# A change to a kernel

A Trainium2 kernel in Tile. Each change is traced through the code before it is run; then its result is given, and at the end why.

## The inputs

From the reference program:

~~~python
D_MODEL = 1024
BATCH = 1
SEQ = 256
DEPTH = 1
DEC_BATCH = 1
DEC_SEQ = 2048
PAST_LEN = 512
GRID_W = 64
N_HEADS = 4
HEAD_DIM = 64
V_DIM = 2 * HEAD_DIM
ATTN_WIDTH = N_HEADS * V_DIM
QK_WIDTH = N_HEADS * 2 * HEAD_DIM
N_FOUR_GROUPS = 4
FOUR_GROUP = 128
FOUR_WIDTH = N_FOUR_GROUPS * FOUR_GROUP
PROJ_WIDTH = 2 * QK_WIDTH + ATTN_WIDTH + FOUR_WIDTH
MIX_WIDTH = ATTN_WIDTH + FOUR_WIDTH
D_FF = 4 * D_MODEL
ROPE_BASE = 10000.0
ROPE_AXIS_DIM = HEAD_DIM // 2
Q_BLOCK = 128
EPS = 1e-6
kernel_name = "hybrid_diffattn_fnet_prefix_dit_step"
_drawn_inputs = setup_inputs
def setup_inputs(seed: int = 0) -> dict:
    key = jax.random.key(seed)
    ks = jax.random.split(key, 24)
    f32 = jnp.float32
    nrm = lambda k, shape, s: (jax.random.normal(k, shape, f32) * s)
    return {
        'x_prompt': nrm(ks[0], (BATCH, SEQ, D_MODEL), 1.0),
        'x_sample': nrm(ks[1], (DEC_BATCH, DEC_SEQ, D_MODEL), 1.0),
        'c': nrm(ks[2], (DEC_BATCH, D_MODEL), 1.0),
        'cache_k': nrm(ks[3], (DEC_BATCH, DEPTH, PAST_LEN, N_HEADS, 2, HEAD_DIM), 1.0),
        'cache_v': nrm(ks[4], (DEC_BATCH, DEPTH, PAST_LEN, N_HEADS, V_DIM), 1.0),
        'c_ctx': nrm(ks[5], (D_MODEL,), 1.0),
        'w_mod': nrm(ks[6], (DEPTH, D_MODEL, 6 * D_MODEL), 0.5 * D_MODEL ** -0.5),
        'b_mod': nrm(ks[7], (DEPTH, 6 * D_MODEL), 0.02),
        'norm1_g': 1.0 + nrm(ks[8], (DEPTH, D_MODEL), 0.02),
        'w_in': nrm(ks[9], (DEPTH, D_MODEL, PROJ_WIDTH), D_MODEL ** -0.5),
        'q_norm_g': 1.0 + nrm(ks[10], (DEPTH, HEAD_DIM), 0.02),
        'k_norm_g': 1.0 + nrm(ks[11], (DEPTH, HEAD_DIM), 0.02),
        'lambda_q1': nrm(ks[12], (DEPTH, HEAD_DIM), 0.1),
        'lambda_k1': nrm(ks[13], (DEPTH, HEAD_DIM), 0.1),
        'lambda_q2': nrm(ks[14], (DEPTH, HEAD_DIM), 0.1),
        'lambda_k2': nrm(ks[15], (DEPTH, HEAD_DIM), 0.1),
        'subln_g': 1.0 + nrm(ks[16], (DEPTH, V_DIM), 0.02),
        'w_four': nrm(ks[17], (DEPTH, N_FOUR_GROUPS, FOUR_GROUP, FOUR_GROUP), FOUR_GROUP ** -0.5),
        'w_out': nrm(ks[18], (DEPTH, MIX_WIDTH, D_MODEL), MIX_WIDTH ** -0.5),
        'norm2_g': 1.0 + nrm(ks[19], (DEPTH, D_MODEL), 0.02),
        'w1': nrm(ks[20], (DEPTH, D_MODEL, D_FF), D_MODEL ** -0.5),
        'w2': nrm(ks[21], (DEPTH, D_FF, D_MODEL), D_FF ** -0.5),
    }
def setup_inputs(seed=0):
    import zlib
    import numpy as np
    out = dict(_drawn_inputs(seed))
    spreads = {}
    factors = {'cache_k': 4.783,
     'cache_v': 4.024,
     'norm1_g': 3.117,
     'q_norm_g': 8.0,
     'k_norm_g': 2.759,
     'lambda_q1': 8.0,
     'lambda_k1': 3.667,
     'lambda_q2': 64.0,
     'lambda_k2': 8.0,
     'subln_g': 23.943,
     'norm2_g': 6.17}
    for name, (base, spread) in spreads.items():
        noise = np.random.default_rng([zlib.crc32(name.encode()), seed]).standard_normal(out[name].shape)
        drawn = base * np.exp(spread * noise) if base else spread * noise
        out[name] = __import__('jax').numpy.asarray(drawn.astype(out[name].dtype))
    for name, factor in factors.items():
        out[name] = (out[name] * factor).astype(out[name].dtype)
    return out
~~~

## The kernel

This version passes the check below. Parts that the changes do not touch are left out, as marked.

~~~python
import math
from contextlib import ExitStack
import numpy as np
import concourse.bass as bass
import concourse.tile as tile
from concourse import mybir
from concourse.masks import make_identity
F32 = mybir.dt.float32
F32R = mybir.dt.float32r
AF = mybir.ActivationFunctionType
ALU = mybir.AluOpType
AX = mybir.AxisListType
PSUM = bass.MemoryType.PSUM
DRAM = bass.MemoryType.DRAM
P = 128
D = 1024
KD = D // P
NP = 256
NS = 2048
NT = NP + NS
# ... lines 21 to 23 left out
EPS = 1e-6
LAM_INIT = 0.8 - 0.6 * math.exp(-0.3 * 0)
GRID_W = 64
TSTEP, TPROMPT, AVS = 5.2, 1.3, 6
FULL = (4, 14)
def f32(ap):
    return ap.bitcast(F32)
def body(tc, a, out):
    nc = tc.nc
    ctx = ExitStack()
    with ctx:
        const = ctx.enter_context(tc.tile_pool(name="const", bufs=1))
        dram = ctx.enter_context(tc.tile_pool(name="dram", bufs=1, space=DRAM))
        def cst(name, shape, dt=F32):
            return const.tile(shape, dt, tag=name, name=name)
        def scratch(name, shape):
            return dram.tile(shape, F32, tag=name, name=name)
        fp, fs = scratch("fp", [NP, 512]), scratch("fs", [NS, 512])
        vs = scratch("vs", [NS, 512])
        NK = (PAST + NS, NP)
# ... lines 44 to 50 stand in the diff
        HB = NT // 2
        hop = [[scratch(f"hd{p}_{b}", [P, 4, 384]) for b in range(3)] for p in range(8)]
        t6d = [scratch(f"t6_{k}", [P, 512]) for k in range(16)]
        sop = [[scratch(f"sd{p}_{b}", [P, 16, 384]) for b in range(3)] for p in range(8)]
        ident = cst("ident", [P, P])
        make_identity(nc, ident)
        mhalf = cst("mhalf", [P, 16])
        nc.vector.memset(mhalf, -0.5)
        ones = cst("ones", [P, 1])
        nc.vector.memset(ones, 1.0)
        modc = cst("modc", [P, 48, 2])
        scale1 = cst("scale1", [P, KD, 2])
        scale2 = cst("scale2", [P, KD, 2])
        cols = cst("cols", [P, P])
        qg, kg = cst("qg", [P, P]), cst("kg", [P, P])
        nlam = cst("nlam", [P, 1])
        def pow_mhalf(dst, src, n):
            nc.gpsimd.tensor_tensor(dst, src, mhalf[:, :n], op=ALU.pow)
        def mm3(ps, lh, ll, rh, rl, first, last):
            nc.tensor.matmul(ps, lh, rh, start=first, stop=False)
            nc.tensor.matmul(ps, lh, rl, start=False, stop=False)
            nc.tensor.matmul(ps, ll, rh, start=False, stop=last)
        def setup_small(pool, pps):
            rows = pool.tile([P, P], F32, tag="t2", name="rows", bufs=6)
# ... lines 75 to 81 left out
            e = pool.tile([16, P], F32, tag="t2", name="e", bufs=6)
# ... lines 83 to 86 left out
            pr = pps.tile([P, P], F32, tag="pg", name="pr")
# ... lines 88 to 97 left out
            lq = pool.tile([P, 4, 64], F32, tag="t2", name="lq", bufs=6)
# ... lines 99 to 106 left out
        wmod = a["w_mod"][0].rearrange("(k p) n -> p k n", p=P)
        def mod_load(pool, gi):
            w = [pool.tile([P, 2, 512], F32, tag="st4", name=f"wm{gi}_{i}") for i in range(4)]
            for i in range(4):
                nc.sync.dma_start(w[i], wmod[:, 2 * i:2 * i + 2, gi * 512:gi * 512 + 512])
            return w
# ... lines 113 to 115 left out
        def mod_group(t2, pps, gi, w):
            pr = pps.tile([P, 512], F32, tag="pg", name=f"pr{gi}")
# ... lines 118 to 121 left out
            pm = pps.tile([P, 4, 2], F32, tag="pm", name=f"pm{gi}")
# ... lines 123 to 125 left out
        def mod_group_v(t2, pps, gi, w):
            pm = pps.tile([P, 4, 2], F32, tag="pm", name=f"pm{gi}")
# ... lines 128 to 138 left out
        def mk_scale(dst, c0, gcol):
            nc.vector.tensor_scalar_add(dst, modc[:, c0:c0 + KD, :], 1.0)
            nc.vector.tensor_mul(dst, dst, cols[:, gcol:gcol + KD].unsqueeze(2).to_broadcast([P, KD, 2]))
        def mk_gate(pps, dst, c0, s, halves=(0, 1)):
            for hf in halves:
                pg = pps.tile([P, 512], F32, tag="pg", name=f"pg{c0}_{s}_{hf}", bufs=1)
                for j in range(4):
                    col = modc[:, c0 + hf * 4 + j, s:s + 1]
                    nc.tensor.matmul(pg[:, j * P:(j + 1) * P], col.to_broadcast([P, P]), ident, start=True, stop=True)
                nc.scalar.copy(dst[:, hf * 512:hf * 512 + 512], pg)
        def norm(pool, xt, nm, dst=None):
            junk = pool.tile([P, D], mybir.dt.bfloat16, tag="nsq", name=f"nsq{nm}", bufs=1)
            ss = pool.tile([P, 1], F32, tag="nss", name=f"nss{nm}")
            nc.scalar.activation(junk, xt, AF.Square, accum_out=ss)
            nc.vector.tensor_scalar(ss, ss, 1.0 / D, EPS, op0=ALU.mult, op1=ALU.add)
            rs = pool.tile([P, 1], F32, tag="nrs", name=f"nrs{nm}")
            pow_mhalf(rs, ss, 1)
            nc.vector.tensor_scalar_mul(xt if dst is None else dst, xt, rs)
        def mod_T(pool, pps, xn, scale, shift0, s, nm, bufs=1):
            hT = pool.tile([P, KD, P], F32, tag="hT", name=f"hT{nm}", bufs=bufs)
            for b in range(2):
                pt = pps.tile([P, 4, P], F32, tag="pt", name=f"pt{nm}_{b}")
                for j in range(4):
                    k = b * 4 + j
                    nc.tensor.transpose(pt[:, j, :], xn[:, k * P:(k + 1) * P], ident)
                for j in range(4):
                    k = b * 4 + j
# ... lines 166 to 182 stand in the diff
                nc.sync.dma_start(X[i], (a["x_prompt"][0][i * P:i * P + P] if i < 2 else
                                         a["x_sample"][0][i * P - NP:i * P - NP + P]))
            def transposed(i):
                s = 1 if i < 2 else 0
                hT = mod_T(p1, pp, X.pop(i), scale1, 0, s, f"a{i}")
                hh = p1.tile([P, KD, P], F32R, tag="hh", name=f"hh{i}")
                hl = p1.tile([P, KD, P], F32R, tag="hl", name=f"hl{i}")
                nc.vector.tensor_copy(hh, hT)
                nc.vector.tensor_sub(hl, hT, f32(hh))
                HH[i] = hh, hl
            def proj(i, g):
                ps = pp.tile([P, 512], F32, tag="pj", name=f"pj{i}_{g}", bufs=4)
                hh, hl = HH[i]
# ... lines 196 to 225 stand in the diff
                                             gt[:, 0:64].unsqueeze(1).to_broadcast([P, 8, 64]))
                        if m == 1:
                            nc.sync.dma_start(out[2][i * P:i * P + P], o)
                    else:
                        tb = p1.tile([P, P], F32, tag="tb", name=f"tb{i}_{m}")
                        nc.vector.tensor_mul(tb, rp, gt)
                        nc.vector.tensor_mul(o.rearrange("p (g d) -> p g d", d=64),
                                             qn.rearrange("p (g d) -> p g d", d=64),
                                             tb[:, 0:64].unsqueeze(1).to_broadcast([P, 8, 64]))
                        t = t2(f"qt{i}_{m}")
                        tv = t.rearrange("p (g x h j) -> p x g h j", x=2, h=2, j=16)
                        qv = qn.rearrange("p (g x h j) -> p x g h j", x=2, h=2, j=16)
                        bv = tb[:, 64:128].rearrange("p (x h j) -> p x h j", h=2, j=16)
                        for x in range(2):
                            nc.vector.tensor_mul(tv[:, x], qv[:, x, :, ::-1, :],
# ... lines 241 to 247 stand in the diff
                    nc.tensor.transpose(pt[:, h, :], src[:, h * P:h * P + P], ident)
                hi, lo = t2r(f"{nm}h"), t2r(f"{nm}l")
                ptf = pt.rearrange("p h t -> p (h t)")
                nc.scalar.copy(hi, ptf)
                nc.vector.tensor_sub(lo, ptf, f32(hi))
                return [f32(x).rearrange("p (h t) -> p h t", h=H) for x in (hi, lo)]
            def k_store(s, kt, hl):
                for m in range(2):
# ... lines 256 to 275 stand in the diff
            def v_post(i):
                s = 1 if i < 2 else 0
                n = i if s else i - 2
                ps = PJ.pop((i, 2))
# ... lines 280 to 350 stand in the diff
                proj(i, 1)
                qk_T(i - 1)
                squares(i, 1)
                proj(i, 2)
                qk_post(i)
                v_post(i)
                proj(i, 3)
                f_post(i)
                if i % 2 and mg < 12:
# ... lines 360 to 406 stand in the diff
                    if d is None:
                        continue
                    py = pp.tile([P, 512], F32, tag="y", name="py")
# ... lines 410 to 513 stand in the diff
                    self.s, self.h, self.nm = s, h, f"{'sp'[s]}{h}"
                    self.nk = NK[s]
                    self.nkt, self.nbk = self.nk // P, (self.nk + 511) // 512
                    self.ng = (NS, NP)[s] // 256
                    self.tok0 = (NP, 0)[s] // P
                    self.hc = slice(h * P, h * P + P)
                def load_k(self):
                    self.KS = []
                    for m in range(2):
                        t = ak.tile([P, self.nk], F32R, tag=f"KS{m}_{self.s}", name=f"KS{m}{self.nm}")
                        nc.sync.dma_start(f32(t), kd[self.s][self.h, m])
                        self.KS.append(t)
                def load_v(self):
                    s, h = self.s, self.h
                    self.V = ak.tile([P, self.nkt, 2, P], F32R, tag=f"V_{s}", name=f"V{self.nm}")
                    nc.sync.dma_start(f32(self.V), vd[s][h])
                    self.vf = {}
                    if not s:
                        for kb in FULL:
                            t = ak.tile([P, 2, P], F32, tag=f"vf{kb}", name=f"vf{kb}{self.nm}")
# ... lines 534 to 536 left out
            class Group:
# ... lines 538 to 547 left out
                def fill(self, j, m, b):
                    if m == 0 and b == 0:
                        nm = f"{self.nm}_{j}"
                        self.mx[j] = at.tile([P, 2, 8], F32, tag="mx", name=f"mx{nm}", bufs=4)
                        self.sm[j] = at.tile([P, 2, 8], F32, tag="smx", name=f"sm{nm}", bufs=4)
# ... lines 553 to 563 left out
                def exp(self, j, m, b):
# ... lines 565 to 572 left out
                    else:
                        x = int(c0 >= PCUT)
                        if (j, x) not in self.p1:
                            self.p1[j, x] = at.tile([P, min(nk, (PCUT, 2560 - PCUT)[x])], F32, tag=f"P1{x}_{self.hd.s}", name=f"P1{nm}_{x}")
                        dst = self.p1[j, x][:, c0 - x * PCUT:c0 - x * PCUT + w]
                    nc.scalar.activation(dst, S, AF.Exp, bias=self.mx[j][:, m, 6:7], accum_out=self.sm[j][:, m, b:b + 1])
                def combine(self, j):
# ... lines 580 to 584 left out
                    for x in range(2):
                        lo, hi = (0, PCUT)[x], min(nk, (PCUT, 2560)[x])
# ... lines 587 to 592 left out
                def tr(self, kb):
                    pt = pS.tile([P, 4, P], F32, tag="pt", name=f"pt{self.nm}_{kb}", bufs=2)
# ... lines 595 to 609 left out
                        self.po = pS.tile([P, 512], F32, tag="po", name=f"po{self.nm}")
# ... lines 611 to 706 left out
        NF = DFF // P // 2
        ms1 = ctx.enter_context(tc.tile_pool(name="m_s1", bufs=2, side="right"))
        w1s = a["w1"][0].rearrange("(k p) f -> p k f", p=P)
        RAW, HR = {}, {}
# ... lines 711 to 714 left out
            t = ms1.tile([P, 512], F32, tag="raw", name=nm, bufs=8)
# ... lines 716 to 730 left out
        with ExitStack() as c4:
            wp = c4.enter_context(tc.tile_pool(name="o_w", bufs=1))
            t4 = c4.enter_context(tc.tile_pool(name="o_t", bufs=2))
# ... lines 734 to 740 left out
                w = t4.tile([P, D], F32, tag="wr", name=f"wo{k}", bufs=3)
# ... lines 742 to 757 left out
                pm = pp.tile([P, 4, P], F32, tag="pm", name=f"pmx{i}", bufs=1)
# ... lines 759 to 769 left out
                po = pp.tile([P, 512], F32, tag="po", name=f"po4_{i}_{hf}", bufs=3)
# ... lines 771 to 813 left out
        ms2 = ctx.enter_context(tc.tile_pool(name="m_s2", bufs=2, side="right", reuse_waits="tile"))
        OPB, AHEAD = 9, 6
# ... lines 816 to 818 left out
        def op(nm, shared=True):
            if shared:
                return [ms2.tile([P, 512], F32R, tag=f"op{x}", name=f"op{x}{nm}", bufs=OPB) for x in "hl"]
# ... lines 822 to 851 left out
            hi, lo = (pool.tile([P, 2, 384], F32R, tag=f"s{x}", name=f"s{x}{m}", bufs=bufs) for x in "hl")
# ... lines 853 to 863 left out
        with ExitStack() as c5:
            hp = c5.enter_context(tc.tile_pool(name="m_h", bufs=1, reuse_waits="tile"))
            t5 = c5.enter_context(tc.tile_pool(name="m_t", bufs=2, reuse_waits="tile"))
            pp = c5.enter_context(tc.tile_pool(name="m_p", bufs=2, space=PSUM))
            WO, HO, PSB, U, G = {}, {}, {}, {}, {}
# ... lines 869 to 911 left out
            def squares():
                for q, nm, z in SQ:
                    g = t5.tile([P, 384], F32, tag=f"g{nm}", name=f"g{nm}_{q}")
                    nc.scalar.activation(g, z, AF.Relu)
                    nc.scalar.activation(g, g, AF.Square)
                    G[q, nm] = g
                SQ.clear()
# ... lines 919 to 1013 left out
        with ExitStack() as c6:
            wk = own["wk"] = c6.enter_context(tc.tile_pool(name="y_w", bufs=2, reuse_waits="tile"))
            t6 = own["t6"] = c6.enter_context(tc.tile_pool(name="y_t", bufs=2, reuse_waits="tile"))
            pp = c6.enter_context(tc.tile_pool(name="y_p", bufs=2, space=PSUM, reuse_waits="tile"))
# ... lines 1018 to 1057 left out
            PREP, BLOCKS = {}, {6: 1, 5: 2, 7: 2, 4: 2}
# ... lines 1059 to 1072 left out
                        ps = [pp.tile([P, 512], F32, tag="ps", name=f"ps{i}_{b}_{j}", bufs=6) for j in range(3)]
# ... lines 1074 to 1156 left out
~~~

## The check

Each version is built for the chip and then run in the instruction-level simulator with its race detector on. The run must end, and the outputs must be finite and agree with the reference within bounds. A version can fail by a data race, a semaphore race, a deadlock, NaN or inf, wrong values, a read of memory that it has not written, or a refusal by the build. The simulator fills memory that was never written with NaN and refuses most reads of bytes that still belong to an earlier tile. Tile gives a tile its slot at its first write; tiles of one tag take their slots in the order in which the code first writes them, while other ready work may be reordered; a deadlock over slots is found when the kernel is built.

## Change 1, to the kernel above

~~~diff
--- before.py
+++ after.py
@@ -44,7 +44,6 @@
         kd = [scratch(f"kd{s}", [H, 2, P, NK[s]]) for s in range(2)]
         vd = [scratch(f"vd{s}", [H, P, NK[s] // P, 2, P]) for s in range(2)]
         qd = [scratch(f"qd{s}", [H, (NS, NP)[s] // 256, P, 2, 2, 256]) for s in range(2)]
-        fr = scratch("fr", [NS, 512])
         att = [scratch(f"att{i}", [P, 512]) for i in range(NT // P)]
         four = scratch("four", [512, NT])
         xnew = [scratch(f"xnew{i}", [P, D]) for i in range(NT // P)]
@@ -166,17 +165,26 @@
                     nc.scalar.activation(hT[:, k, :], pt[:, j, :], AF.Identity,
                                          bias=modc[:, shift0 + k, s:s + 1], scale=scale[:, k, s:s + 1])
             return hT
+        perm = ExitStack()
+        pj = perm.enter_context(tc.tile_pool(name="perm", bufs=1, side="right"))
+        jm, k0, kn = (pj.tile([P, P], F32, tag=x, name=x) for x in ("jm", "k0", "kn"))
+        for t in (jm, k0, kn):
+            nc.vector.memset(t, 0.0)
+        nc.vector.tensor_copy(jm[:, 1:P], ident[:, P - 1:0:-1])
+        nc.vector.tensor_copy(k0[:, 0:1], ident[:, 0:1])
+        nc.vector.tensor_scalar_mul(kn[:, 0:1], ident[:, 0:1], -1.0)
+        right = ExitStack()
+        wr = right.enter_context(tc.tile_pool(name="p1wr", bufs=1, side="right"))
         with ExitStack() as c1:
             p1 = c1.enter_context(tc.tile_pool(name="p1", bufs=2))
             wp = c1.enter_context(tc.tile_pool(name="p1w", bufs=1))
             pp = c1.enter_context(tc.tile_pool(name="p1p", bufs=2, space=PSUM))
             pps = c1.enter_context(tc.tile_pool(name="p0p", bufs=1, space=PSUM))
-            st = c1.enter_context(tc.tile_pool(name="p0s", bufs=4))
             N1 = NT // P
             def t2(nm):
                 return p1.tile([P, 512], F32, tag="t2", name=nm, bufs=6)
             def t2r(nm):
-                return p1.tile([P, 512], F32R, tag="t2r", name=nm, bufs=6)
+                return po.tile([P, 512], F32R, tag="t2r", name=nm, bufs=6)
             X, HH, PJ, RS, QK = {}, {}, {}, {}, {}
             def load(i):
                 X[i] = p1.tile([P, D], F32, tag="x", name=f"x{i}")
@@ -196,30 +204,36 @@
                 for k in range(KD):
                     mm3(ps, hh[:, k, :], hl[:, k, :], wh[g][k], wl[g][k], k == 0, k == KD - 1)
                 PJ[i, g] = ps
-            def squares(i, m):
+            def squares(i, m, single=False):
                 if m == 0:
                     RS[i] = (p1.tile([P, 16], F32, tag="qss", name=f"qss{i}"), p1.tile([P, 16], F32, tag="qrs", name=f"qrs{i}"))
                 ss, rs = RS[i]
                 sq = t2(f"sq{i}_{m}")
                 nc.scalar.activation(sq, PJ[i, m], AF.Square)
                 nc.vector.tensor_reduce(ss[:, m * 8:m * 8 + 8], sq.rearrange("p (g d) -> p g d", d=64), axis=AX.X, op=ALU.add)
-                if m == 1:
-                    nc.vector.tensor_scalar(ss, ss, 1.0 / 64, EPS, op0=ALU.mult, op1=ALU.add)
-                    pow_mhalf(rs, ss, 16)
-            def qk_post(i):
+                c = slice(m * 8, m * 8 + 8) if single else slice(0, 16)
+                if m == 1 or single:
+                    nc.vector.tensor_scalar(ss[:, c], ss[:, c], 1.0 / 64, EPS, op0=ALU.mult, op1=ALU.add)
+                    nc.gpsimd.tensor_tensor(rs[:, c], ss[:, c], mhalf[:, c], op=ALU.pow)
+            RP = {}
+            def rope_load(i):
+                if i >= 2:
+                    RP[i] = p1.tile([P, P], F32, tag="rp", name=f"rp{i}")
+                    nc.scalar.dma_start(RP[i], a["rope"][i * P - NP:i * P - NP + P])
+            def qk_post(i, ms=(0, 1)):
                 s = i < 2
-                if not s:
-                    rp = p1.tile([P, P], F32, tag="rp", name=f"rp{i}")
-                    nc.scalar.dma_start(rp, a["rope"][i * P - NP:i * P - NP + P])
-                rs = RS.pop(i)[1]
-                res = []
-                for m in range(2):
+                if ms[0] == 0:
+                    rope_load(i)
+                rp = RP.get(i)
+                rs = RS[i][1]
+                res = QK.setdefault(i, [])
+                for m in ms:
                     gt = (qg, kg)[m]
                     qn = t2(f"qn{i}_{m}")
                     nc.vector.tensor_mul(qn.rearrange("p (g d) -> p g d", d=64),
                                          PJ.pop((i, m)).rearrange("p (g d) -> p g d", d=64),
                                          rs[:, m * 8:m * 8 + 8].unsqueeze(2).to_broadcast([P, 8, 64]))
-                    o = p1.tile([P, 512], F32, tag="qo", name=f"qo{i}_{m}", bufs=2)
+                    o = po.tile([P, 512], F32, tag="qo", name=f"qo{i}_{m}", bufs=2)
                     if s:
                         nc.vector.tensor_mul(o.rearrange("p (g d) -> p g d", d=64),
                                              qn.rearrange("p (g d) -> p g d", d=64),
@@ -241,7 +255,6 @@
                                                  bv[:, x].unsqueeze(1).to_broadcast([P, 8, 2, 16]))
                         nc.vector.tensor_add(o, o, t)
                     res.append(o)
-                QK[i] = res
             def head_T(src, nm):
                 pt = pp.tile([P, 4, P], F32, tag="pt", name=f"pt{nm}")
                 for h in range(H):
@@ -256,20 +269,25 @@
                     for x in range(2):
                         nc.sync.dma_start(kd[s][:, m, x * 64:x * 64 + 64, kt * P:kt * P + P].rearrange("h p k -> p h k"),
                                           hl[x][m * 64:m * 64 + 64])
-            def qk_T(i):
+            def k_T(i):
                 s = 1 if i < 2 else 0
-                q, k = QK.pop(i)
                 n = i if s else i - 2
-                k_store(s, n if s else 4 + n, head_T(k, f"kT{i}"))
-                hl = head_T(q, f"qT{i}")
+                k_store(s, n if s else 4 + n, head_T(QK[i][1], f"kT{i}"))
+            def q_T(i):
+                s = 1 if i < 2 else 0
+                n = i if s else i - 2
+                hl = head_T(QK[i][0], f"qT{i}")
                 for m in range(2):
                     for x in range(2):
                         for d in range(2):
                             nc.sync.dma_start(qd[s][:, n // 2, d * 64:d * 64 + 64, x, m, n % 2 * P:n % 2 * P + P]
                                               .rearrange("h p k -> p h k"), hl[x][m * 64:m * 64 + 64])
-            def v_split(s, kt, src, hi_eng, nm):
+            def qk_T(i):
+                k_T(i)
+                q_T(i)
+            def v_split(s, kt, src, nm):
                 hi, lo = t2r(f"{nm}h"), t2r(f"{nm}l")
-                (nc.scalar.copy if hi_eng else nc.vector.tensor_copy)(hi, src)
+                nc.scalar.copy(hi, src)
                 nc.vector.tensor_sub(lo, src, f32(hi))
                 for x, t in enumerate((hi, lo)):
                     nc.sync.dma_start(vd[s][:, :, kt, x, :].rearrange("h p e -> p h e"), f32(t).rearrange("p (h e) -> p h e", h=H))
@@ -280,71 +298,76 @@
                 o = t2(f"vo{i}")
                 nc.scalar.copy(o, ps)
                 nc.sync.dma_start(out[3][n * P:n * P + P] if s else vs[n * P:n * P + P], o)
-                v_split(s, n if s else 4 + n, o, 0, f"v{i}")
+                v_split(s, n if s else 4 + n, o, f"v{i}")
             def f_post(i):
                 s = 1 if i < 2 else 0
                 n = i if s else i - 2
                 o = t2(f"fo{i}")
                 nc.scalar.copy(o, PJ.pop((i, 3)))
                 nc.sync.dma_start((fp if s else fs)[n * P:n * P + P], o)
-                if not s:
-                    r0 = n * P
-                    cnt = P - 1 if r0 == 0 else P
-                    lo = 1 if r0 == 0 else r0
-                    nc.scalar.dma_start(fr[NS - r0 - P + 1:NS - lo + 1].rearrange("r (b c) -> b r c", b=4),
-                                        fs[lo:lo + cnt][::-1].rearrange("r (b c) -> b r c", b=4))
-                    if r0 == 0:
-                        nc.scalar.dma_start(fr[0:1], fs[0:1])
             def cache_tile(c):
                 o = t2(f"ck{c}")
                 nc.scalar.dma_start(o, ck[c * P:c * P + P])
                 k_store(0, c, head_T(o, f"ckT{c}"))
                 o = t2(f"cv{c}")
                 nc.scalar.dma_start(o, cv[c * P:c * P + P])
-                v_split(0, c, o, 1, f"cv{c}")
+                v_split(0, c, o, f"cv{c}")
             ck = a["cache_k"][0, 0].rearrange("t h m d -> t (h m d)")
             cv = a["cache_v"][0, 0].rearrange("t h d -> t (h d)")
             setup_small(p1, pps)
             load(0)
             load(1)
-            for gi in (0, 1, 2, 3):
-                (mod_group, mod_group_v)[gi % 2](t2, pps, gi, mod_load(st, gi))
-            norm(p1, X[0], "a0")
-            mk_scale(scale1, 8, 80)
-            wh = [[wp.tile([P, 512], F32R, tag=f"wh{g}_{k}", name=f"wh{g}_{k}") for k in range(KD)] for g in range(4)]
-            wl = [[wp.tile([P, 512], F32R, tag=f"wl{g}_{k}", name=f"wl{g}_{k}") for k in range(KD)] for g in range(4)]
+            wh, wl = ([[(wp if g == 2 else wr).tile([P, 512], F32R, tag=f"w{x}{g}_{k}", name=f"w{x}{g}_{k}") for k in range(KD)]
+                       for g in (0, 1, 2, 3)] for x in "hl")
             wsrc = a["w_in"][0].rearrange("(k p) n -> p k n", p=P)
-            transposed(0)
-            for g in range(4):
-                for kk in range(4):
-                    w = st.tile([P, 2, 512], F32, tag="st4", name=f"win{g}_{kk}")
-                    nc.sync.dma_start(w, wsrc[:, 2 * kk:2 * kk + 2, g * 512:g * 512 + 512])
-                    for j in range(2):
-                        k = kk * 2 + j
-                        nc.scalar.copy(wh[g][k], w[:, j, :])
-                        (nc.vector if k % 3 else nc.gpsimd).tensor_sub(wl[g][k], w[:, j, :], f32(wh[g][k]))
-                proj(0, g)
-                if g == 0:
-                    norm(p1, X[1], "a1")
-                    transposed(1)
-                    load(2)
-                if g < 2:
-                    squares(0, g)
-                if g == 2:
-                    qk_post(0)
-                    v_post(0)
-                if g == 3:
-                    f_post(0)
-            wm = None
-            for i in range(1, N1):
+            with tc.tile_pool(name="p0r", bufs=3, side="right") as rows:
+                def row(src, nm):
+                    w = rows.tile([P, 2048], F32, tag="row", name=nm)
+                    nc.sync.dma_start(w, src)
+                    return w
+                pr = [pp.tile([P, 512], F32, tag="pj", name=f"pr{gi}", bufs=4) for gi in range(4)]
+                for k in range(KD):
+                    w = row(wmod[:, k, 0:2048], f"wm{k}")
+                    for gi in range(4):
+                        nc.tensor.matmul(pr[gi][0:2, :], cols[:, k:k + 9:8], w[:, gi * 512:gi * 512 + 512], start=(k == 0), stop=(k == KD - 1))
+                pm = pps.tile([P, 16, 2], F32, tag="pg", name="pm16")
+                for gi in range(4):
+                    r = t2(f"mr{gi}")
+                    (nc.vector.tensor_copy if gi % 2 else nc.scalar.copy)(r[0:2, :], pr[gi][0:2, :])
+                    for j in range(4):
+                        nc.tensor.transpose(pm[:, gi * 4 + j, :], r[0:2, j * P:(j + 1) * P], ident[0:2, 0:2])
+                nc.vector.tensor_add(modc[:, 0:16, :], pm, cols[:, 32:48].unsqueeze(2).to_broadcast([P, 16, 2]))
+                mk_scale(scale1, 8, 80)
+                norm(p1, X[0], "a0")
+                transposed(0)
+                norm(p1, X[1], "a1")
+                PJ.update({(0, g): pp.tile([P, 512], F32, tag="pj", name=f"pj0_{g}", bufs=4) for g in range(4)})
+                for k in range(KD):
+                    w = row(wsrc[:, k, :], f"win{k}")
+                    for g in range(4):
+                        c = slice(g * 512, g * 512 + 512)
+                        nc.scalar.copy(wh[g][k], w[:, c])
+                        (nc.gpsimd if g == 3 else nc.vector).tensor_sub(wl[g][k], w[:, c], f32(wh[g][k]))
+                    for g in range(4):
+                        mm3(PJ[0, g], HH[0][0][:, k, :], HH[0][1][:, k, :], wh[g][k], wl[g][k], k == 0, k == KD - 1)
+                    if k == 4:
+                        transposed(1)
+                        load(2)
+            po = c1.enter_context(tc.tile_pool(name="p1o", bufs=2, reuse_waits="tile"))
+            squares(0, 0)
+            squares(0, 1)
+            qk_post(0)
+            v_post(0)
+            f_post(0)
+            wm, LAST = None, N1 - 1
+            for i in range(1, LAST):
                 mg = 3 + (i + 1) // 2
                 if i % 2 and mg < 12:
-                    wm = mod_load(st, mg)
+                    wm = mod_load(po, mg)
                 if i + 1 < N1:
                     norm(p1, X[i + 1], f"a{i + 1}")
                 proj(i, 0)
-                if i + 1 < N1:
-                    transposed(i + 1)
+                transposed(i + 1)
                 if i + 2 < N1:
                     load(i + 2)
                 squares(i, 0)
@@ -360,47 +383,85 @@
                     mod_group_v(t2, pps, mg, wm)
                 if i in (4, 6, 8, 10):
                     cache_tile((i - 4) // 2)
-            qk_T(N1 - 1)
             mk_scale(scale2, 32, 88)
-        with ExitStack() as c2:
-            fw = c2.enter_context(tc.tile_pool(name="f_w", bufs=1))
-            ft = c2.enter_context(tc.tile_pool(name="f_t", bufs=2))
-            pp = c2.enter_context(tc.tile_pool(name="f_p", bufs=2, space=PSUM))
-            def pair(tag, nm, bufs, w=512):
-                return [ft.tile([P, 512], F32R, tag=tag, name=f"{nm}{x}", bufs=bufs)[:, :w] for x in "hl"]
-            def split(src, nm):
-                hi, lo = pair("src", nm, 20)
-                nc.scalar.copy(hi, src)
-                nc.vector.tensor_sub(lo, src, f32(hi))
-                return hi, lo
-            def load_dft(nm, n, w):
-                res = []
-                for t in range(n // P):
-                    m = ft.tile([P, 512], F32, tag="dft", name=f"{nm}{t}", bufs=3)
-                    nc.scalar.dma_start(m[:, :w], a[nm][t * P:t * P + P])
-                    hi, lo = pair("mat", f"{nm}{t}", 20, w)
+            V = nc.vector
+            with tc.manual_schedule():
+                proj(LAST, 3)
+                qk_T(LAST - 1)
+                f_post(LAST)
+                proj(LAST, 0)
+                squares(LAST, 0, True)
+                proj(LAST, 1)
+                squares(LAST, 1, True)
+                right.close()
+                fa = right.enter_context(tc.tile_pool(name="f_a", bufs=2, side="right", reuse_waits="tile"))
+                def ft32(pool, tag, nm, bufs):
+                    return pool.tile([P, 512], F32, tag=tag, name=nm, bufs=bufs)
+                def split(src, nm, pool, tag, bufs):
+                    hi, lo = (ft32(pool, tag, f"{nm}{x}", bufs).bitcast(F32R) for x in "hl")
+                    nc.scalar.copy(hi, src)
+                    V.tensor_sub(lo, src, f32(hi))
+                    return hi, lo
+                def dft(nm, t, w, pool, tag, bufs, raw, nraw, rpool=None):
+                    m = ft32(rpool or pool, raw, f"{nm}{t}", nraw)
+                    nc.sync.dma_start(m[:, :w], a[nm][t * P:t * P + P])
+                    hi, lo = (pool.tile([P, w], F32R, tag=tag, name=f"{nm}{t}{x}", bufs=bufs) for x in "hl")
                     nc.scalar.copy(hi, m[:, :w])
                     nc.gpsimd.tensor_sub(lo, m[:, :w], f32(hi))
-                    res.append((hi, lo))
-                return res
-            c128 = fw.tile([P, P], F32, tag="c128", name="c128")
-            s128 = fw.tile([P, P], F32, tag="s128", name="s128")
-            nc.scalar.dma_start(c128, a["c128"])
-            nc.scalar.dma_start(s128, a["s128"])
+                    return hi, lo
+                FA, FB, DS, SS = {}, {}, {}, {}
+                def f_load(t):
+                    FA[t] = ft32(fa, "fa", f"fa{t}", 8)
+                    nc.sync.dma_start(FA[t], fs[t * P:t * P + P])
+                    FB[t] = ft32(fa, "fb", f"fb{t}", 4)
+                    nc.sync.dma_start(FB[t], fs[t * P + 1024:t * P + 1152])
+                def f_fold(t):
+                    SS[t] = ft32(fa, "ss", f"ss{t}", 8)
+                    V.tensor_add(SS[t], FA[t], FB[t])
+                    V.tensor_sub(FA[t], FA[t], FB[t])
+                    DS[t] = FA[t]
+                def rev(d, T, t, pool, tag, **kw):
+                    ps = pool.tile([P, 512], F32, tag=tag, name=f"rev{T}_{t}", **kw)
+                    nc.tensor.matmul(ps, jm, d[2 * T - 1 - t], start=True, stop=False)
+                    nc.tensor.matmul(ps, kn if t == 0 else k0, d[(2 * T - t) % (2 * T)], start=False, stop=True)
+                    return ps
+                def even_odd(d, T, t, ps, e, o):
+                    V.tensor_sub(e, d[t], ps)
+                    V.tensor_add(o, d[t], ps)
+                    if t == 0:
+                        V.tensor_copy(o[0:1, :], d[T][0:1, :])
+                co, so = [], []
+                for t in range(4):
+                    f_load(t)
+                    f_fold(t)
+                proj(LAST, 2)
+                qk_post(LAST, (0,))
+                for t in range(4, 8):
+                    f_load(t)
+                    f_fold(t)
+                    if t == 5:
+                        v_post(LAST)
+                for t in range(4):
+                    co.append(dft("c2048", t, 512, fa, "mat", 16, "fb", 4))
+                qk_post(LAST, (1,))
+                q_T(LAST)
+                def src_pair(d, T, t, ps):
+                    e, o = (ft32(fa, "fb", f"{x}{T}_{t}", 4) for x in "eo")
+                    even_odd(d, T, t, ps, e, o)
+                    return e, o
+                E, O, LATE = {}, {}, {}
+                for t in range(2):
+                    e, LATE[t] = src_pair(DS, 4, t, rev(DS, 4, t, pp, "pt"))
+                    E[t] = split(e, f"E{t}", fa, "src", 12)
+                for t in range(2):
+                    O[t] = split(LATE[t], f"O{t}_", fa, "src", 12)
+                k_T(LAST)
+        with ExitStack() as c2:
+            fw = c2.enter_context(tc.tile_pool(name="f_w", bufs=1, reuse_waits="tile"))
+            ft = c2.enter_context(tc.tile_pool(name="f_t", bufs=2, reuse_waits="tile"))
+            pp = c2.enter_context(tc.tile_pool(name="f_p", bufs=2, space=PSUM, reuse_waits="tile"))
+            ys = [fw.tile([P, NS], F32, tag=f"ys{g}", name=f"ys{g}") for g in range(4)]
             cw = []
-            for g in range(4):
-                w = ft.tile([P, P], F32, tag="wf", name=f"wf{g}")
-                nc.scalar.dma_start(w, a["w_four"][0, g])
-                pw = pp.tile([P, 512], F32, tag="mx", name=f"pw{g}")
-                nc.tensor.matmul(pw[:, 0:P], c128, w, start=True, stop=True)
-                nc.tensor.matmul(pw[:, P:2 * P], s128, w, start=True, stop=True)
-                r = fw.tile([P, 3, P], F32R, tag=f"cwh{g}", name=f"cwh{g}")
-                l = fw.tile([P, 3, P], F32R, tag=f"cwl{g}", name=f"cwl{g}")
-                nc.scalar.copy(r[:, 0:2, :], pw[:, 0:2 * P].rearrange("p (t c) -> p t c", t=2))
-                nc.vector.tensor_sub(l[:, 0:2, :], pw[:, 0:2 * P].rearrange("p (t c) -> p t c", t=2), f32(r[:, 0:2, :]))
-                nc.vector.tensor_scalar_mul(r[:, 2, :], f32(r[:, 1, :]), -1.0)
-                nc.vector.tensor_scalar_mul(l[:, 2, :], f32(l[:, 1, :]), -1.0)
-                cw.append((r, l))
             def yT(dst, g, A, B, w, mirror_dst=None):
                 r, l = cw[g]
                 for d, si in ((dst, 2), (mirror_dst, 1)):
@@ -410,104 +471,131 @@
                     mm3(py[:, :w], r[:, 0, :], l[:, 0, :], A[0][:, :w], A[1][:, :w], True, False)
                     mm3(py[:, :w], r[:, si, :], l[:, si, :], B[0][:, :w], B[1][:, :w], False, True)
                     nc.scalar.copy(d, py[:, :w])
-            def ab(g, src, mats, w, nm):
-                res = []
-                for q in range(len(src)):
-                    pa = pp.tile([P, 512], F32, tag="ab", name=f"pab{nm}{g}_{q}")
-                    n = len(src[q])
-                    for t in range(n):
-                        mm3(pa[:, :w], src[q][t][0][:, g * P:g * P + P], src[q][t][1][:, g * P:g * P + P],
-                            mats[q][t][0], mats[q][t][1], t == 0, t == n - 1)
-                    hi = ft.tile([P, 512], F32R, tag=f"abh{q}", name=f"abh{nm}{g}_{q}")
-                    lo = ft.tile([P, 512], F32R, tag=f"abl{q}", name=f"abl{nm}{g}_{q}")
-                    nc.scalar.copy(hi[:, :w], pa[:, :w])
-                    nc.vector.tensor_sub(lo[:, :w], pa[:, :w], f32(hi[:, :w]))
-                    res.append((hi, lo))
-                return res
-            V = nc.vector
-            def tmp(nm):
-                return ft.tile([P, 512], F32, tag="tmp", name=nm, bufs=5)
-            c256, s256 = load_dft("c256", 256, 256), load_dft("s256", 256, 256)
-            src = []
-            for t in range(2):
-                f = tmp(f"fpt{t}")
-                nc.sync.dma_start(f, fp[t * P:t * P + P])
-                src.append(split(f, f"fpt{t}"))
-            for g in range(4):
-                A, B = ab(g, (src, src), (c256, s256), 256, "p")
+            def pab(nm):
+                return pp.tile([P, 512], F32, tag="ab", name=f"pab{nm}", bufs=5)
+            def ab_mm(pa, g, src, mat, w, first, last):
+                mm3(pa[:, :w], src[0][:, g * P:g * P + P], src[1][:, g * P:g * P + P], mat[0], mat[1], first, last)
+            def evac(pa, q, w, nm):
+                hi = ft.tile([P, 512], F32R, tag=f"abh{q}", name=f"abh{nm}", bufs=4 - 2 * q)
+                lo = ft.tile([P, 512], F32R, tag=f"abl{q}", name=f"abl{nm}", bufs=4 - 2 * q)
+                nc.scalar.copy(hi[:, :w], pa[:, :w])
+                V.tensor_sub(lo[:, :w], pa[:, :w], f32(hi[:, :w]))
+                return hi, lo
+            def ab(g, q, src, mats, w, nm):
+                pa = pab(f"{nm}{g}_{q}")
+                n = len(src)
+                for t in range(n):
+                    ab_mm(pa, g, src[t], mats[t], w, t == 0, t == n - 1)
+                return evac(pa, q, w, f"{nm}{g}_{q}")
+            def put_odd(g, A, B):
+                yo = ys[g].rearrange("p (j t) -> p j t", t=2)
+                yT(yo[:, 0:512, 1], g, A, B, 512, yo[:, 1023:511:-1, 1])
+            def put_prompt(g, A, B):
                 y = ft.tile([P, NP], F32, tag="yp", name=f"yp{g}")
                 yT(y, g, A, B, 256)
-                nc.sync.dma_start(four[g * P:g * P + P, 0:NP], y)
-            def ld(row, nm, rev=False):
-                f = ft.tile([P, 512], F32, tag="ld", name=f"{nm}_{row}_{int(rev)}", bufs=10)
-                nc.sync.dma_start(f, fr[NS - row:NS - row + P] if rev else fs[row:row + P])
-                return f
-            def ld1(r):
-                x = ft.tile([1, 512], F32, tag="sm", name=f"sm{r}", bufs=4)
-                nc.sync.dma_start(x, fs[r:r + 1])
-                return x
-            ys = [fw.tile([P, NS], F32, tag=f"ys{g}", name=f"ys{g}") for g in range(4)]
-            co, so = load_dft("c2048", 512, 512), load_dft("s2048", 512, 512)
-            E, O = [], []
-            for t in range(4):
-                x0, x2 = ld(t * P, "n0"), ld(t * P + 1024, "n2")
-                r1, r2 = ld(1024 - t * P, "r1", True), ld(2048 - t * P, "r2", True)
-                V.tensor_sub(x0, x0, x2)
-                V.tensor_sub(r1, r1, r2)
-                e, o = tmp(f"e{t}"), tmp(f"o{t}")
-                V.tensor_sub(e, x0, r1)
-                V.tensor_add(o, x0, r1)
-                if t == 0:
-                    u, v = ld1(512), ld1(1536)
-                    V.tensor_sub(o[0:1, :], u, v)
-                E.append(split(e, f"E{t}"))
-                O.append(split(o, f"O{t}"))
-            for g in range(4):
-                A, B = ab(g, (E, O), (co, so), 512, "o")
-                yo = ys[g].rearrange("p (j t) -> p j t", t=2)
-                yT(yo[:, 0:512, 1], g, A, B, 512, yo[:, 1023:511:-1, 1])
-            c2, s2 = load_dft("c1024", 256, 256), load_dft("s1024", 256, 256)
-            E, O = [], []
-            for t in range(2):
-                x0, x1, x2, x3 = (ld(t * P + 512 * j, f"q{j}") for j in range(4))
-                r1, r2, r3, r4 = (ld(r - t * P, f"s{r}", True) for r in (1024, 2048, 512, 1536))
-                V.tensor_add(x0, x0, x2)
-                V.tensor_add(x1, x1, x3)
-                V.tensor_sub(x0, x0, x1)
-                V.tensor_add(r3, r3, r4)
-                V.tensor_add(r1, r1, r2)
-                V.tensor_sub(r3, r3, r1)
-                e, o = tmp(f"e2{t}"), tmp(f"o2{t}")
-                V.tensor_sub(e, x0, r3)
-                V.tensor_add(o, x0, r3)
-                if t == 0:
-                    u, v, w_, z = (ld1(r) for r in (256, 1280, 768, 1792))
-                    V.tensor_add(u, u, v)
-                    V.tensor_add(w_, w_, z)
-                    V.tensor_sub(o[0:1, :], u, w_)
-                E.append(split(e, f"E2{t}"))
-                O.append(split(o, f"O2{t}"))
-            for g in range(4):
-                A, B = ab(g, (E, O), (c2, s2), 256, "e")
+                nc.scalar.dma_start(four[g * P:g * P + P, 0:NP], y)
+            def put_even(g, A, B):
                 ye = ys[g].rearrange("p (j t) -> p j t", t=4)
                 yT(ye[:, 0:256, 2], g, A, B, 256, ye[:, 511:255:-1, 2])
-            c3, s3 = load_dft("c512", 512, 512), load_dft("s512", 512, 512)
-            S2 = []
-            for t in range(4):
-                x0, x1, x2, x3 = (ld(t * P + 512 * j, f"u{j}") for j in range(4))
-                V.tensor_add(x0, x0, x2)
-                V.tensor_add(x1, x1, x3)
-                V.tensor_add(x0, x0, x1)
-                S2.append(split(x0, f"S2{t}"))
-            for g in range(4):
-                A, B = ab(g, (S2, S2), (c3, s3), 512, "f")
+            def put_four(g, A, B):
                 ye = ys[g].rearrange("p (j t) -> p j t", t=4)
                 yT(ye[:, :, 0], g, A, B, 512)
-                nc.sync.dma_start(four[g * P:g * P + P, NP:NT], ys[g])
+                nc.scalar.dma_start(four[g * P:g * P + P, NP:NT], ys[g])
+            cp, sp, c2m, s2m, c3, s3, sp_, E2, O2, S2, D2 = [], [], [], [], [], [], [], {}, {}, {}, {}
+            def d_prompt(t):
+                cp.append(dft("c256", t, 256, ft, "mat2", 16, "fb", 4, fa))
+                sp.append(dft("s256", t, 256, ft, "mat2", 16, "fb", 4, fa))
+            def s_prompt(t):
+                f = ft32(fa, "fb", f"fpt{t}", 4)
+                nc.sync.dma_start(f, fp[t * P:t * P + P])
+                sp_.append(split(f, f"fpt{t}", fa, "fa", 8))
+            def fold2(t):
+                D2[t] = ft32(fa, "fa", f"d2_{t}", 8)
+                V.tensor_sub(D2[t], SS[t], SS[t + 4])
+                V.tensor_add(SS[t], SS[t], SS[t + 4])
+            def d_even(t):
+                c2m.append(dft("c1024", t, 256, ft, "mat2", 16, "fb", 4, fa))
+                s2m.append(dft("s1024", t, 256, ft, "mat2", 16, "fb", 4, fa))
+            def s_even(t):
+                e, o = src_pair(D2, 2, t, rev(D2, 2, t, pp, "y"))
+                E2[t] = split(e, f"E2{t}", ft, "src2", 8)
+                O2[t] = split(o, f"O2{t}", ft, "src2", 8)
+            def d_four(m, nm, t):
+                m.append(dft(nm, t, 512, fa, "mat", 16, "fb", 4))
+            def s_four(t):
+                S2[t] = split(SS[t], f"S2{t}", fa, "src", 12)
+            PREP = ([(d_prompt, t) for t in range(2)] + [(s_prompt, t) for t in range(2)] + [(fold2, t) for t in range(4)] +
+                    [(d_even, t) for t in range(2)] + [(s_even, t) for t in range(2)] +
+                    [(d_four, c3, "c512", t) for t in range(4)] + [(s_four, t) for t in range(4)] +
+                    [(d_four, s3, "s512", t) for t in range(4)])
+            def prep(n):
+                for _ in range(min(n, len(PREP))):
+                    fn, *args = PREP.pop(0)
+                    fn(*args)
+            with tc.manual_schedule():
+                c128 = fw.tile([P, P], F32, tag="c128", name="c128")
+                s128 = fw.tile([P, P], F32, tag="s128", name="s128")
+                wf = fw.tile([P, 4, P], F32, tag="wf", name="wf")
+                nc.sync.dma_start(c128, a["c128"])
+                nc.sync.dma_start(s128, a["s128"])
+                nc.sync.dma_start(wf, a["w_four"][0].rearrange("g p c -> p g c"))
+                for t in (2, 3):
+                    e, o = src_pair(DS, 4, t, rev(DS, 4, t, pp, "y"))
+                    E[t] = split(e, f"E{t}", fa, "src", 12)
+                    LATE[t] = o
+                    if t == 2:
+                        so.append(dft("s2048", 0, 512, fa, "mat", 16, "fb", 4))
+                paE = [pab(f"E{g}") for g in range(4)]
+                for t in range(4):
+                    for g in range(4):
+                        ab_mm(paE[g], g, E[t], co[t], 512, t == 0, t == 3)
+                    if t == 0:
+                        O[2] = split(LATE[2], "O2_", fa, "src", 12)
+                        so.append(dft("s2048", 1, 512, fa, "mat", 16, "fb", 4))
+                    if t == 1:
+                        so.append(dft("s2048", 2, 512, fa, "mat", 16, "fb", 4))
+                    if t == 2:
+                        so.append(dft("s2048", 3, 512, fa, "mat", 16, "fb", 4))
+                A = [evac(paE[0], 0, 512, "E0")]
+                for h in range(2):
+                    pw = pp.tile([P, 512], F32, tag="mx", name=f"pw{h}", bufs=1)
+                    for j in range(2):
+                        nc.tensor.matmul(pw[:, j * 256:j * 256 + P], c128, wf[:, 2 * h + j, :], start=True, stop=True)
+                        nc.tensor.matmul(pw[:, j * 256 + P:j * 256 + 256], s128, wf[:, 2 * h + j, :], start=True, stop=True)
+                    r = fw.tile([P, 2, 3, P], F32R, tag=f"cwh{h}", name=f"cwh{h}")
+                    l = fw.tile([P, 2, 3, P], F32R, tag=f"cwl{h}", name=f"cwl{h}")
+                    pv = pw.rearrange("p (g t c) -> p g t c", g=2, t=2)
+                    nc.scalar.copy(r[:, :, 0:2, :], pv)
+                    V.tensor_sub(l[:, :, 0:2, :], pv, f32(r[:, :, 0:2, :]))
+                    V.tensor_scalar_mul(r[:, :, 2, :], f32(r[:, :, 1, :]), -1.0)
+                    V.tensor_scalar_mul(l[:, :, 2, :], f32(l[:, :, 1, :]), -1.0)
+                    cw += [(r[:, j], l[:, j]) for j in range(2)]
+                A += [evac(paE[g], 0, 512, f"E{g}") for g in range(1, 4)]
+                O[3] = split(LATE[3], "O3_", fa, "src", 12)
+                pend = None
+                for g in range(4):
+                    B = ab(g, 1, [O[t] for t in range(4)], so, 512, "o")
+                    if pend:
+                        put_odd(*pend)
+                    pend = g, A[g], B
+                    prep(3)
+                for src, mats, w, nm, put in ((lambda: (sp_, sp_), (cp, sp), 256, "p", put_prompt),
+                                              (lambda: ([E2[t] for t in range(2)], [O2[t] for t in range(2)]), (c2m, s2m), 256, "e", put_even),
+                                              (lambda: ([S2[t] for t in range(4)],) * 2, (c3, s3), 512, "f", put_four)):
+                    for g in range(4):
+                        x = src()
+                        nA = ab(g, 0, x[0], mats[0], w, nm)
+                        nB = ab(g, 1, x[1], mats[1], w, nm)
+                        (last_put if nm != "p" or g else put_odd)(*pend)
+                        last_put, pend = put, (g, nA, nB)
+                        prep(2)
+                last_put(*pend)
+            right.close()
+            perm.close()
         with ExitStack() as c3_:
-            ak = c3_.enter_context(tc.tile_pool(name="a_k", bufs=2))
-            at = c3_.enter_context(tc.tile_pool(name="a_t", bufs=2))
-            pS = c3_.enter_context(tc.tile_pool(name="a_ps", bufs=1, space=PSUM))
+            ak = c3_.enter_context(tc.tile_pool(name="a_k", bufs=2, side="right", reuse_waits="tile"))
+            at = c3_.enter_context(tc.tile_pool(name="a_t", bufs=2, reuse_waits="tile"))
+            pS = c3_.enter_context(tc.tile_pool(name="a_ps", bufs=1, space=PSUM, reuse_waits="tile"))
             PCUT = 1024
             class Head:
                 def __init__(self, s, h):
~~~

### Trace

1. The diff in order.
 - The DRAM scratch `fr` and its reversed stores go.
 - New right-side pools: `perm` (`jm`, `k0`, `kn`), then `wr`, holding `wh`/`wl` for g 0, 1, 3. g 2 stays in `wp`.
 - `st` goes. `t2r` and `qo` move to `po` (bufs=2), and `mod_load` uses `po`.
 - `squares`, `qk_post` and `qk_T` are divided so that the last token tile can be done in halves.
 - Startup: 2048-wide `row` tiles, `pr` in tag `pj`, `pm16` in tag `pg`, and tile 0 projected over four banks at once.
 - The last tile runs under `manual_schedule`, interleaved with the DFT folds in `fa`.
 - The Fourier stage c2 is rewritten: `rev` by matmul, a `PREP` list, pending puts.
 - Attention pools change wait mode, and `ak` changes side.

2. Startup PSUM. `pt` 2 + `pj` 4 + `pg` 1 + `pm` 1 = 8 banks. `pr[0..3]` fill the four `pj` slots, and the `mr` copies empty them before `pj0_0..3` are written. Each group has its own bank, so `start=(k == 0)` clears no other group's bits, which the Trainium skill's PSUM page gives as bank-wide. `cols[:, k:k+9:8]` at k=7 gives columns 7 and 15, two rows of output. The bias `cols[:, 32:48]` precedes column 80 by 48 columns, matching `modc`'s 48. The lines that fill `cols` are left out.

3. SBUF at startup. `const` is about 2,688 bytes. `p1`: x 8,192, hT 4,096, hh and hl 16,384, t2 12,288, nsq 2,048, rp and tb 2,048, small about 400, so 45,456. `wp` 32,768; `perm` 1,536; `wr` 48 × 2,048 = 98,304; `row` 24,576. The sum is 205,328, under about 208 KiB. After `row` closes, `po` takes t2r 12,288 + qo 4,096 + st4 8,192 = 24,576, the same. It fits.

4. Does `st4` with two slots stall? `mod_load` makes four tiles, and w[2]'s DMA needs w[0] released by `mod_group_v` further down. This is in the ordinary loop, not a manual block, so the w[2] DMA can be deferred while later ready work runs. w[0]'s readers need only w[0] unless the left-out body of `mod_group_v` joins all four before the first is finished with. Those lines are not printed; nothing printed closes a cycle. This stays the main residual risk.

5. Loop: `range(1, 17)`. At i=16 `transposed(17)` runs, so `HH[17]` exists. mg runs 4 (i=1) to 11 (i=15), and `pr` covers 0 to 3. `qk_T(i - 1)` at i=1 takes `QK[0]` from `qk_post(0)`. After the loop `qk_T(16)` frees both `qo` slots before `qk_post(17, (0,))` takes one.

6. Last tile. `squares(.., True)` writes rs columns 0:8, then 8:16, each before its `qk_post`. `RP[17]` is loaded by the first half and kept for the second. `proj(17, 3)`, `0` and `1` come before `right.close()`; `proj(17, 2)` comes after it but reads `wh[2]` from `wp`, still open. `q_T` and `k_T` follow both halves. The worry about reading closed weights closes on `(wp if g == 2 else wr)`.

7. `fa` size: fa 8 + fb 4 + ss 8 + mat 16 + src 12 = 48 tiles × 2,048 = 98,304, exactly `wr`'s bytes. c2: ys 32,768; c128, s128 and wf 3,072; cwh and cwl 12,288; ab 12 × 2,048 = 24,576; yp 2,048; mat2 16,384; src2 16,384: 107,520. With 98,304 + 1,536 + 2,688 that is 210,048, under about 208 KiB. PSUM: ab 5 + y 2 + mx 1 = 8.

8. Arithmetic of the reversal. `jm[:, 1:P] = ident[:, P-1:0:-1]` puts a one at row 128−j of column j, so output row j is row 128−j of tile 2T−1−t. Row 0 comes from row 0 of tile 2T−t through `k0`. For t=0, d[1024] = x[1024] − x[2048], and the old `fr[0] = fs[0]` makes that x[1024] − x[0] = −d[0], which `kn` supplies. D2 behaves likewise: s[512] − s[1024] = −D2[0]. Old `o[0]` was x[512] − x[1536] = `DS[4]` row 0, and for the even set D2[256] = `D2[2]` row 0; `d[T][0:1, :]` gives both. `jm` and its kin are memset in full first, so no NaN enters the matmul.

9. Slots in manual order, where a wait on later work would hang.
 - `fb`: FB0..3, FB4..7, four raws, e0 o0 e1 o1. Each is read before its slot is wanted, with LATE[0] and LATE[1] consumed by the O splits. In c2: e2, o2, m0, e3, o3, then m1, which may want o2's slot; `O[2] = split(LATE[2], ...)` stands before it. The next raws, `s2048` tiles 2 and 3, come at t=1 and t=2 while LATE[3] still holds its slot, and take slots of tiles read before them; the first raw in `prep` comes after `O[3]` reads LATE[3].
 - `src`: E0, E1, O0, O1, E2, E3 fill 12. O[2] takes E0's slots after the t=0 matmuls, and O[3] takes E1's after t=1.
 - `mat`: co 8 + so 8 = 16; c512 follows paE, and s512 follows the odd loop.
 - `fa`: 8 DS, all finished after `rev` t=3, then sp_ 4 + D2 4.
 - `mat2` 8 + 8 and `src2` 8 are exact.

 No tag asks for a slot before its release is issued.

10. Pending puts. `abh0` has 4 slots, `abh1` 2. B of g=2 needs B0's slot, and `put_odd(0)` was issued at g=1. For "p" g=0, nA takes A[0]'s slot (put) and nB takes B2's slot (put at g=3). `put_odd` of g=3 is selected for "p", g=0, and `last_put` carries the later ones. `PREP` has 24 entries: 12 go in the odd loop (through `s_even`), 8 in "p", 4 in "e" at g 0 and 1. Each list is complete before its consumer. `cw` is filled before the first `yT`.

11. Operands. `rev` reads fp32 SBUF operands into PSUM. `even_odd` takes one PSUM input on VectorE. `gpsimd` works only on SBUF. `pw`'s four matmuls in a bank each stand alone, so clearing bits harms nothing. `f_load(7)` reads rows of `fs` that `f_post(17)` wrote through a tracked DRAM tile. `ak` moves right after `right` and `perm` close, and `ms1` opens only after the attention block has ended.

12. Weighing. Reversal signs, lifetimes and space all close. The riskiest new access is o2/m1 in `fb`, closed by the `O[2]` split placed before the DFT load. What remains open is the two-slot `st4` against unseen lines, a build deadlock if it goes wrong. The forecast is that the version passes.

Verdict before the run: it passes the check (chance of passing: 75 in 100).

### Result

The version passed the check. It also gave the right result on a Trainium2 chip.

## Why change 1 passed

A near version deadlocked:

~~~text
DeadlockException: Deadlock detected!
Tile E21h_5042 (needed by I-5044, InstTensorCopy from kernel.py::402) is waiting for a slot of tag 'src2' of pool 'f_t' (bufs=8); all of that tag's slots are held by E20h_5027, E20l_5028, O20h_5031, O20l_5032, fpt0h_4874, fpt0l_4875, fpt1h_4913, fpt1l_4914.
Tile c5122_5132 (needed by I-5133, InstDMACopy from kernel.py::407) is waiting for a slot of tag 'fb' of pool 'f_a' (bufs=4); all of that tag's slots are held by c5120_5088, c5121_5094, e2_1_5038, o2_1_5039.
If the tiles on a line above must be live at the same time, raise bufs= for their tag or give some of them another tag.
[cut]
~~~

From that version to this one (the hunks that bear on the fault; 3 others are left out):

~~~diff
--- before.py
+++ after.py
@@ -508,5 +509,5 @@
                 f = ft32(fa, "fb", f"fpt{t}", 4)
                 nc.sync.dma_start(f, fp[t * P:t * P + P])
-                sp_.append(split(f, f"fpt{t}", ft, "src2", 8))
+                sp_.append(split(f, f"fpt{t}", fa, "fa", 8))
             def fold2(t):
                 D2[t] = ft32(fa, "fa", f"d2_{t}", 8)
~~~

The easiest break was slot lifetime in the Fourier stage under `tc.manual_schedule()`: `PREP` runs `s_prompt`, then `s_even`, inside the odd loop, while the prompt sources are read only by the later "p" loop.

The line that holds is `sp_.append(split(f, f"fpt{t}", fa, "fa", 8))`. Tag `fa` has 8 slots. `DS` is last read at `t in (2, 3)`, before any `prep`; then 4 `sp_` tiles and 4 `D2` tiles fill exactly 8. `src2` is left with E2 and O2: 2 tiles t × 2 × hi/lo = 8.

The near version put `sp_` in `src2`, so 4 + 8 = 12 tiles wanted 8 slots. Its message lists E20 and O20 (4) and fpt0 and fpt1 (4) as holders while `E21h_5042` waits. The fpt tiles free only after prompt matmuls issued after that split, so the cycle closes. The `fb` line is likely secondary: `e2_1_5038` and `o2_1_5039` await the blocked splits, and the `c5120` and `c5121` copies likely stand behind the same ScalarE copy. The section on the check states the rule that Tile gives a tile its slot at its first write; the message shows `E21h_5042` waiting for a slot at the copy that needs it. The message is cut, so other lines are unseen.

The trace in hindsight. The forecast was right. Step 9 decided it: "then sp_ 4 + D2 4" and "`src2` 8 are exact" both recount, and they are the two tags that the repair touches: the near version overfilled `src2`, and the repair moves `sp_` into `fa`. The byte sums in steps 3 and 7 (205,328 and 210,048) and the 24 `PREP` entries in step 10 also recount.



Step 12 named o2/m1 as riskiest; the near run's `src2` tag was the tighter place. Step 4 rested on left-out lines of `mod_group_v`; the passing build settles that doubt, as no slot deadlock arose. Step 2 left the fill of `cols` open, which the right result settles.

To carry over. When work is put in a manually fixed order, count for each tag the tiles still awaiting a later reader when the next tile is first written. Prefetched operands sharing a tag with a later stage's operands need slots for both if the later ones are first written, in the fixed order, before the prefetched ones are last read, and that last read depends on those writes or on work behind them in an engine's fixed order.
